# A change to a kernel

A Trainium2 kernel in Tile for eight cores. Each change is traced through the code before it is run; then its result is given, and at the end why.

## The reference

~~~python
import jax, jax.numpy as jnp
from jax import lax
import numpy as np
D_MODEL = 1024
BATCH = 1
SEQ = 1024
DEPTH = 2
N_HEADS = D_MODEL // 128
QK_NOPE_DIM = 64
QK_ROPE_DIM = 32
QK_HEAD_DIM = QK_NOPE_DIM + QK_ROPE_DIM
V_HEAD_DIM = 64
ATTN_WIDTH = N_HEADS * V_HEAD_DIM
Q_LORA_RANK = D_MODEL // 4
KV_LORA_RANK = D_MODEL // 4
ROPE_THETA = 10000.0
Q_BLOCK = 128
FOURIER_WIDTH = D_MODEL // 2
FOURIER_GROUP_DIM = 128
N_FOURIER_GROUPS = FOURIER_WIDTH // FOURIER_GROUP_DIM
N_BRANCHES = 2
NORM_EPS = 1e-6
IN_WIDTH = (Q_LORA_RANK + KV_LORA_RANK + QK_ROPE_DIM + ATTN_WIDTH
            + 2 * FOURIER_WIDTH + N_BRANCHES * D_MODEL)
kernel_name = "hybrid_mla_fourier_gated_encoder"
def _rms_norm(x, g):
    xf = x.astype(jnp.float32)
    y = xf * lax.rsqrt(jnp.mean(xf * xf, axis=-1, keepdims=True) + NORM_EPS)
    return (y * g.astype(jnp.float32)).astype(x.dtype)
def _rope_tables(seq_len, dtype):
    half = QK_ROPE_DIM // 2
    inv_freq = ROPE_THETA ** (-jnp.arange(half, dtype=jnp.float32) / half)
    pos = jnp.arange(seq_len, dtype=jnp.float32)
    ang = pos[:, None] * inv_freq[None, :]
    return jnp.cos(ang).astype(dtype), jnp.sin(ang).astype(dtype)
def _apply_rope(x, cos, sin):
    half = QK_ROPE_DIM // 2
    x1, x2 = x[..., :half], x[..., half:]
    c, s = cos[:, None, :], sin[:, None, :]
    return jnp.concatenate([x1 * c - x2 * s, x2 * c + x1 * s], axis=-1)
def _split_in(p):
    sizes = [Q_LORA_RANK, KV_LORA_RANK, QK_ROPE_DIM, ATTN_WIDTH,
             FOURIER_WIDTH, FOURIER_WIDTH, D_MODEL]
    idx = []
    acc = 0
    for s in sizes:
        acc += s
        idx.append(acc)
    return jnp.split(p, idx, axis=-1)
def _bidirectional_attention(q, k, v):
    b, h, s, dk = q.shape
    nb = s // Q_BLOCK
    scale = QK_HEAD_DIM ** -0.5
    qb = q.reshape(b, h, nb, Q_BLOCK, dk).transpose(2, 0, 1, 3, 4)
    def one_block(q_blk):
        sc = jnp.einsum('bhqd,bhkd->bhqk', q_blk, k).astype(jnp.float32) * scale
        p = jax.nn.softmax(sc, axis=-1)
        return jnp.einsum('bhqk,bhkd->bhqd', p.astype(v.dtype), v)
    o = lax.map(one_block, qb)
    return o.transpose(1, 2, 0, 3, 4).reshape(b, h, s, V_HEAD_DIM)
def _mla_branch(c_q, c_kv, k_pe, q_latent_g, kv_latent_g, w_uq, w_ukv,
                q_head_g, k_head_g, cos, sin):
    b, s, _ = c_q.shape
    q = (_rms_norm(c_q, q_latent_g) @ w_uq).reshape(b, s, N_HEADS, QK_HEAD_DIM)
    kv = (_rms_norm(c_kv, kv_latent_g) @ w_ukv).reshape(b, s, N_HEADS, QK_NOPE_DIM + V_HEAD_DIM)
    k_nope, v = kv[..., :QK_NOPE_DIM], kv[..., QK_NOPE_DIM:]
    k_pe_h = jnp.broadcast_to(k_pe[:, :, None, :], (b, s, N_HEADS, QK_ROPE_DIM))
    k = jnp.concatenate([k_nope, k_pe_h], axis=-1)
    q = _rms_norm(q, q_head_g)
    k = _rms_norm(k, k_head_g)
    q = jnp.concatenate([q[..., :QK_NOPE_DIM], _apply_rope(q[..., QK_NOPE_DIM:], cos, sin)], axis=-1)
    k = jnp.concatenate([k[..., :QK_NOPE_DIM], _apply_rope(k[..., QK_NOPE_DIM:], cos, sin)], axis=-1)
    o = _bidirectional_attention(q.transpose(0, 2, 1, 3), k.transpose(0, 2, 1, 3),
                                 v.transpose(0, 2, 1, 3))
    return o.transpose(0, 2, 1, 3).reshape(b, s, ATTN_WIDTH)
def _fourier_branch(u):
    b, s, _ = u.shape
    ug = u.astype(jnp.float32).reshape(b, s, N_FOURIER_GROUPS, FOURIER_GROUP_DIM)
    f = jnp.real(jnp.fft.fft2(ug, axes=(1, 3), norm='ortho'))
    return f.reshape(b, s, FOURIER_WIDTH).astype(u.dtype)
def setup_float32(seed: int = 0) -> dict:
    key = jax.random.key(0)
    ks = jax.random.split(key, 14)
    L, D = DEPTH, D_MODEL
    def nrm(k, shape, fan_in):
        return jax.random.normal(k, shape, jnp.float32) * fan_in ** -0.5
    def gain(k, shape):
        return 1.0 + 0.05 * jax.random.normal(k, shape, jnp.float32)
    return {
        "x": jax.random.normal(ks[0], (BATCH, SEQ, D), jnp.float32),
        "norm_g": gain(ks[1], (L, D)),
        "w_in": nrm(ks[2], (L, D, IN_WIDTH), D),
        "q_latent_g": gain(ks[3], (L, Q_LORA_RANK)),
        "kv_latent_g": gain(ks[4], (L, KV_LORA_RANK)),
        "w_uq": nrm(ks[5], (L, Q_LORA_RANK, N_HEADS * QK_HEAD_DIM), Q_LORA_RANK),
        "w_ukv": nrm(ks[6], (L, KV_LORA_RANK, N_HEADS * (QK_NOPE_DIM + V_HEAD_DIM)), KV_LORA_RANK),
        "q_head_g": gain(ks[7], (L, QK_HEAD_DIM)),
        "k_head_g": gain(ks[8], (L, QK_HEAD_DIM)),
        "w_attn_proj": nrm(ks[9], (L, ATTN_WIDTH, D), ATTN_WIDTH),
        "w_fourier_proj": nrm(ks[10], (L, FOURIER_WIDTH, D), FOURIER_WIDTH),
        "b_merge": 0.1 * jax.random.normal(ks[11], (L, N_BRANCHES, D), jnp.float32),
        "w_out": nrm(ks[12], (L, D, D), D) * (2 * DEPTH) ** -0.5,
    }
def reference_float32(x, norm_g, w_in, q_latent_g, kv_latent_g, w_uq, w_ukv, q_head_g,
              k_head_g, w_attn_proj, w_fourier_proj, b_merge, w_out):
    _, s, _ = x.shape
    cos, sin = _rope_tables(s, x.dtype)
    for l in range(DEPTH):
        h = _rms_norm(x, norm_g[l])
        p = h @ w_in[l]
        c_q, c_kv, k_pe, z_a, u_f, z_f, g_a, g_f = _split_in(p)
        o_a = _mla_branch(c_q, c_kv, k_pe, q_latent_g[l], kv_latent_g[l], w_uq[l], w_ukv[l],
                          q_head_g[l], k_head_g[l], cos, sin)
        y_a = (o_a * jax.nn.silu(z_a)) @ w_attn_proj[l]
        y_f = (_fourier_branch(u_f) * jax.nn.silu(z_f)) @ w_fourier_proj[l]
        m = (jax.nn.sigmoid(g_a + b_merge[l, 0]) * y_a
             + jax.nn.sigmoid(g_f + b_merge[l, 1]) * y_f)
        x = x + m @ w_out[l]
    return x
_drawn_inputs = setup_float32
def setup_float32(seed=0):
    import zlib
    import numpy as np
    out = dict(_drawn_inputs(seed))
    spreads = {}
    factors = {'norm_g': 4.523,
     'q_latent_g': 8.0,
     'kv_latent_g': 8.0,
     'w_uq': 3.629,
     'w_ukv': 3.277,
     'q_head_g': 8.0,
     'k_head_g': 8.0,
     'w_attn_proj': 3.274,
     'b_merge': 8.0}
    for name, (base, spread) in spreads.items():
        noise = np.random.default_rng([zlib.crc32(name.encode()), seed]).standard_normal(out[name].shape)
        drawn = base * np.exp(spread * noise) if base else spread * noise
        out[name] = __import__('jax').numpy.asarray(drawn.astype(out[name].dtype))
    for name, factor in factors.items():
        out[name] = (out[name] * factor).astype(out[name].dtype)
    return out
def setup_inputs():
    return {k: jnp.asarray(v).astype(jnp.bfloat16) for k, v in setup_float32(0).items()}
def reference(**inputs):
    out = reference_float32(**{k: v.astype(jnp.float32) for k, v in inputs.items()})
    return jax.tree.map(lambda v: v.astype(jnp.bfloat16), out)
~~~

## The kernel

This version passes the check below. Parts that the changes do not touch are left out, as marked.

~~~python
from collections import deque
import numpy as np
from concourse import mybir
import concourse.bass as bass
BF = mybir.dt.bfloat16
F32 = mybir.dt.float32
F16 = mybir.dt.float16
FR = mybir.dt.float32r
AF = mybir.ActivationFunctionType
OP = mybir.AluOpType
AX = mybir.AxisListType
GROUPS = [list(range(8))]
EPS = 1e-6
QK_SCALE = 96.0 ** -0.5
def input_shard_spec():
    return {}
def _tables():
    n = np.arange(128)
    t1 = np.zeros((128, 8, 16, 2))
    for r in range(8):
        k2 = r + 8 * np.arange(16)
        a = 2 * np.pi * np.outer(n, k2) / 128
        t1[:, r, :, 0] = np.cos(a)
        t1[:, r, :, 1] = -np.sin(a)
    t1 = t1.reshape(128, 256) / np.sqrt(128)
    a = 2 * np.pi * np.outer(n, n) / 128
    c, s = np.cos(a) / np.sqrt(128), np.sin(a) / np.sqrt(128)
    t2 = np.concatenate([c, -s, s, c], axis=1)
    tw = np.zeros((8, 128, 2, 128))
    for pid in range(8):
        for j1 in range(8):
            for q in range(16):
                k = pid + 8 * q + 128 * np.arange(8)
                th = 2 * np.pi * j1 * k / 1024
                cols = q + 16 * np.arange(8)
                tw[pid, j1 * 16 + q, 0, cols] = np.cos(th)
                tw[pid, j1 * 16 + q, 1, cols] = np.sin(th)
    tw *= 0.5 / np.sqrt(8)
    inv = 10000.0 ** (-np.arange(16) / 16.0)
    cs = np.zeros((8, 128, 64))
    for pid in range(8):
        ang = ((8 * n + pid)[:, None] * inv[None]).astype(np.float64)
        cs[pid] = np.concatenate([np.cos(ang), np.cos(ang), np.sin(ang), np.sin(ang)], axis=1)
    eye = np.eye(128)
    t16 = np.concatenate([t1, t2], axis=1).astype(np.float16)
    e32 = eye.astype(np.float32)
    return t16, tw.reshape(8, 128, 256).astype(np.float16), cs.astype(np.float32), e32
def kernel(tc, ins, outs):
    nc = tc.nc
    T16, TW, CS, E32 = _tables()
    t16_d = nc.inline_tensor(T16, name="t16_c")
    tw_d = nc.inline_tensor(TW, name="tw_c")
    cs_d = nc.inline_tensor(CS, name="cs_c")
    e32_d = nc.inline_tensor(E32, name="e32_c")
    pid = nc.sync.partition_id()
    ACT, DVE, POOL, PE = nc.scalar, nc.vector, nc.gpsimd, nc.tensor
# ... lines 57 to 63 left out
    ):
        def psW(name, shape=(128, 512), dt=F32):
            return pp.tile(list(shape), dt, name=name, tag="W", bufs=2)
        def psS(name, shape=(128, 512), dt=F32):
            return pp.tile(list(shape), dt, name=name, tag="S", bufs=2)
        def psT(name, shape=(128, 512), dt=F32):
            return pp.tile(list(shape), dt, name=name, tag="T", bufs=2)
        def psO(name, shape=(128, 512), dt=F32):
            return pp.tile(list(shape), dt, name=name, tag="O", bufs=2)
        ACT.preload_act_table_set("natural_log_exp_and_others")
        xrow = cst.tile([128, 1024], BF, name="xrow")
# ... lines 75 to 78 left out
        e32 = cst.tile([128, 128], F32, name="e32")
        ACT.dma_start(out=e32[:], in_=e32_d[:, :])
        vec = cst.tile([48, 128], BF, name="vec")
        ACT.dma_start(out=vec[0:16, :], in_=ins["norm_g"].rearrange("l (k p) -> (l k) p", p=128))
        ACT.dma_start(out=vec[16:48, :], in_=ins["b_merge"].rearrange("l b (k p) -> (l b k) p", p=128))
        vec2 = cst.tile([4, 96], BF, name="vec2")
        ACT.dma_start(out=vec2[0:2, :], in_=ins["q_head_g"][:, :])
        ACT.dma_start(out=vec2[2:4, :], in_=ins["k_head_g"][:, :])
        gh = cst.tile([128, 2, 2, 32], BF, name="gh")
        ACT.dma_start(out=gh[:, 0, :, :], in_=ins["q_head_g"][:, 64:96].unsqueeze(0).broadcast_to([128, 2, 32]))
        ACT.dma_start(out=gh[:, 1, :, :], in_=ins["k_head_g"][:, 64:96].unsqueeze(0).broadcast_to([128, 2, 32]))
        W = [{}, {}]
        def load_lat(l):
            w = W[l]["lat"] = wp.tile([128, 8, 544], BF, name="w_lat")
            src = ins["w_in"][l].rearrange("(k p) c -> p k c", p=128)
            for i in range(8):
                nc.sync.dma_start(out=w[:, i, :], in_=src[:, i, 0:544])
        def load_up(l):
            w = W[l]["ukv"] = wp.tile([128, 2, 1024], BF, name="w_ukv")
            src = ins["w_ukv"][l].rearrange("(k p) c -> p k c", p=128)
            for i in range(2):
                nc.sync.dma_start(out=w[:, i, :], in_=src[:, i, :])
            w = W[l]["uq"] = wp.tile([128, 2, 768], BF, name="w_uq")
            src = ins["w_uq"][l].rearrange("(k p) c -> p k c", p=128)
            for i in range(2):
                nc.sync.dma_start(out=w[:, i, :], in_=src[:, i, :])
# ... lines 105 to 107 left out
        def load_ring(l, nm):
            if nm in ("fp", "ap"):
                w = wgp.tile([128, 4, 1024], BF, name="w_" + nm, tag="g")
# ... lines 111 to 114 left out
            else:
                w = wgp.tile([128, 8, 512], BF, name="w_" + nm, tag="g")
# ... lines 117 to 120 left out
            W[l][nm] = w
        def refill(done=0):
            ring["free"] += done
            while ring["next"] < len(items) and ring["free"] > 0:
                if items[ring["next"]] == (1, "u"):
                    load_lat(1)
                    load_up(1)
                load_ring(*items[ring["next"]])
                ring["next"] += 1
                ring["free"] -= 1
        load_lat(0)
        gl = cst.tile([128, 2, 512], BF, name="gl")
        for l in range(2):
            ACT.dma_start(out=gl[:, l, 0:256], in_=ins["q_latent_g"][l:l + 1, :].broadcast_to([128, 256]))
            ACT.dma_start(out=gl[:, l, 256:512], in_=ins["kv_latent_g"][l:l + 1, :].broadcast_to([128, 256]))
        cs = cst.tile([128, 64], F32, name="cs")
        nc.sync.dma_start(out=cs[:], in_=cs_d[bass.ds(pid, 1)].rearrange("o r d -> (o r) d"))
        load_up(0)
        t16 = cst.tile([128, 768], F16, name="t16")
        ACT.dma_start(out=t16[:], in_=t16_d[:, :])
        tw = cst.tile([128, 256], F16, name="tw")
        nc.sync.dma_start(out=tw[:], in_=tw_d[bass.ds(pid, 1)].rearrange("o r d -> (o r) d"))
# ... lines 143 to 146 left out
        idb = cst.tile([128, 128], BF, name="idb")
        DVE.tensor_copy(idb[:], e32[:])
        idr = cst.tile([128, 128], FR, name="idr")
        DVE.tensor_copy(idr[:], e32[:])
        id2r = cst.tile([128, 128], FR, name="id2r")
        DVE.tensor_scalar_mul(id2r[:], e32[:], 2.0)
        negi = cst.tile([128, 128], BF, name="negi")
        DVE.tensor_scalar_mul(negi[:], e32[:], -1.0)
        onesb = cst.tile([128, 2], BF, name="onesb")
        DVE.memset(onesb[:], 1.0)
        ones16 = cst.tile([128, 128], F16, name="ones16")
        POOL.memset(ones16[:], 1.0)
        epst = cst.tile([128, 1], F32, name="epst")
        POOL.memset(epst[:], EPS)
        nmp = cst.tile([128, 8, 128], BF, name="nmp")
        POOL.memset(nmp[:], 0.0)
        va = cst.tile([128, 8, 128], F16, name="va")
        POOL.memset(va[:, :, 64:128], 2.0)
        recvK = cst.tile([128, 8, 128], FR, name="recvK")
        recvQ = [cst.tile([128, 8, 64], FR, name="recvQ%d" % h) for h in range(2)]
        recvO = [cst.tile([64, 8, 64], F16, name="recvO%d" % h) for h in range(2)]
        recvFV = cst.tile([128, 8, 16, 12], F16, name="recvFV")
        DVE.tensor_copy(recvK[96:97, :, :], ones16[96:97, :].unsqueeze(1).broadcast_to([1, 8, 128]))
        x_ps = psS("x_ps", (128, 8, 128), BF)
        for k in range(8):
            PE.transpose(x_ps[:, k, :], xrow[:, 128 * k:128 * k + 128], idb[:])
        vT_ps = psT("vT_ps", (128, 1024), BF)
        PE.transpose(vT_ps[:, 0:48], vec[:, :], idb[0:48, 0:48])
        vT = cst.tile([128, 48], F32, name="vT")
        DVE.tensor_copy(vT[:], vT_ps[:, 0:48])
        hb = cst.tile([128, 32], F32, name="hb")
        DVE.tensor_scalar_mul(hb[:], vT[:, 16:48], 0.5)
        xT = sb.tile([128, 8, 128], F32, name="xT", bufs=2)
        filler = deque()
        def fill(n=1):
            for _ in range(n):
                if filler:
                    filler.popleft()()
        tabs = []
        def head_tables():
            h_ps = psT("h_ps", (128, 1024), BF)
            PE.transpose(h_ps[0:96, 0:4], vec2[:, :], idb[0:4, 0:4])
            hg = cst.tile([96, 4], F32, name="hg")
            DVE.tensor_copy(hg[:], h_ps[0:96, 0:4])
            gqk = cst.tile([96, 2], F32, name="gqk")
            DVE.memset(gqk[64:96, :], 1.0)
            DVE.tensor_tensor(gqk[0:64, :], hg[0:64, 0:2], hg[0:64, 2:4], op=OP.mult)
            for l in range(2):
                tq = cst.tile([128, 64], F32, name="tq_%d" % l)
                tk = cst.tile([128, 64], F32, name="tk_%d" % l)
                for i in range(2):
                    POOL.tensor_tensor(tk[:, 32 * i:32 * i + 32], cs[:, 32 * i:32 * i + 32], gh[:, 1, l, :], op=OP.mult)
                    POOL.tensor_tensor(tq[:, 32 * i:32 * i + 32], cs[:, 32 * i:32 * i + 32], gh[:, 0, l, :], op=OP.mult)
                tabs.append((gqk, tq, tk))
        with tc.manual_schedule(engines={mybir.EngineType.PE, mybir.EngineType.Activation}):
            for l in range(2):
                w = W[l]
                gT = vT[:, 8 * l:8 * l + 8]
                hi = sb.tile([128, 8, 128], BF, name="hi")
                lo = sb.tile([128, 8, 128], BF, name="lo")
                sq = sb.tile([128, 8, 128], BF, name="sq")
                lat = psO("lat")
                kp = psO("kp")
                def lat_mm(k):
                    for part, src in enumerate((hi, lo)):
                        st, sp = part == 0 and k == 0, part == 1 and k == 7
                        PE.matmul(lat[:, :], src[:, k, :], w["lat"][:, k, 0:512], start=st, stop=sp)
                        PE.matmul(kp[:, 0:32], src[:, k, :], w["lat"][:, k, 512:544], start=st, stop=sp)
                def scale_x(k, src):
                    ACT.activation(hi[:, k, :], src, AF.Copy, scale=gT[:, k:k + 1])
                    DVE.scalar_tensor_tensor(lo[:, k, :], src, gT[:, k:k + 1], hi[:, k, :], op0=OP.mult, op1=OP.subtract)
                if l == 0:
                    for k in range(8):
                        scale_x(k, x_ps[:, k, :])
                        if k % 4 == 3:
                            DVE.tensor_copy(xT[:, k - 3:k + 1, :], x_ps[:, k - 3:k + 1, :])
                            POOL.tensor_tensor(sq[:, k - 3:k + 1, :], xT[:, k - 3:k + 1, :], xT[:, k - 3:k + 1, :], op=OP.mult)
                    for k in range(8):
                        lat_mm(k)
                    head_tables()
                else:
                    xn = sb.tile([128, 8, 128], F32, name="xT", bufs=2)
                    for k in range(8 + 2):
# ... lines 230 to 240 left out
                        if k >= 2:
                            lat_mm(k - 2)
                    xT = xn
                    ACT.preload_act_table_set("natural_log_exp_and_others")
                gqk, tq, tk = tabs[l]
                xg = sb.tile([128, 4, 128], F32, name="xg")
                for k in range(4, 8):
                    POOL.tensor_scalar_mul(xg[:, k - 4, :], xT[:, k, :], gT[:, k:k + 1])
                st = sb.tile([128, 16], F32, name="st", bufs=2)
                ms = psW("ms")
                for k in range(8):
                    PE.matmul(ms[:, 0:2], sq[:, k, :], onesb[:], start=k == 0, stop=k == 7)
                cg = sb.tile([128, 512], F32, name="cg")
                chi = sb.tile([128, 512], BF, name="chi")
                clo = sb.tile([128, 512], BF, name="clo")
                scr = sb.tile([128, 768], F32, name="scr")
                KV, QL = slice(256, 512), slice(0, 256)
# ... lines 258 to 263 left out
                cT = sb.tile([128, 8, 128], BF, name="cT")
# ... lines 265 to 269 left out
                ACT.activation(st[:, 0:1], ms[:, 0:1], AF.Ln, scale=1.0 / 1024, bias=epst[:])
                ACT.activation(st[:, 1:2], st[:, 0:1], AF.Exp, scale=-0.5)
                DVE.tensor_scalar(st[:, 2:3], ms[:, 0:1], EPS / 1024, EPS * EPS, op0=OP.mult, op1=OP.add)
                ACT.activation(scr[:, 0:256], lat[:, KV], AF.Square, accum_out=st[:, 3:4])
                ACT.activation(scr[:, 256:512], lat[:, QL], AF.Square, accum_out=st[:, 4:5])
                dg = sb.tile([128, 128], F16, name="dg")
                POOL.tensor_scalar_mul(dg[:], e32[:], st[:, 1:2])
                kpe = sb.tile([128, 32], F32, name="kpe")
# ... lines 278 to 281 left out
                sqp = sb.tile([128, 32], F32, name="sqp")
# ... lines 283 to 287 left out
                rb_ps = psO("rb_ps")
                PE.matmul(rb_ps[:, 0:128], ones16[:], dg[:], start=True, stop=True)
                rb = sb.tile([128, 128], F32, name="rb")
                ACT.copy(rb[:], rb_ps[:, 0:128])
# ... lines 292 to 298 left out
                hn = sb.tile([128, 8, 128], F16, name="hn")
                POOL.tensor_scalar(st[:, 9:10], st[:, 4:5], 1.0 / 256, st[:, 2:3], op0=OP.mult, op1=OP.add)
                POOL.tensor_scalar_mul(st[:, 9:10], st[:, 9:10], EPS)
                kA = sb.tile([128, 32], F32, name="kA")
                kB = sb.tile([128, 32], F32, name="kB")
# ... lines 304 to 307 left out
                for k in range(4):
                    DVE.scalar_tensor_tensor(hn[:, k, :], xT[:, k, :], gT[:, k:k + 1], rb[:], op0=OP.mult, op1=OP.mult)
                for k in range(4, 8):
                    POOL.tensor_tensor(hn[:, k, :], xg[:, k - 4, :], rb[:], op=OP.mult)
                ssh = sb.tile([128, 48], F32, name="ssh", bufs=2)
                sqk = sb.tile([128, 512], F32, name="sqk")
# ... lines 314 to 316 left out
                qA = sb.tile([128, 8, 32], F32, name="qA")
                qB = sb.tile([128, 8, 32], F32, name="qB")
                qh_ = [q_ps[b][:, 0:384].rearrange("p (h c) -> p h c", c=96) for b in range(2)]
                for b in range(2):
                    ACT.activation(scr[:, 384 * b:384 * b + 384], q_ps[b][:, 0:384], AF.Square)
                    if b == 0:
# ... lines 323 to 325 left out
                    if b == 0:
                        rk = ssh[:, 24:32]
                        DVE.tensor_scalar_mul(ssh[:, 40:48], rk, st[:, 6:7])
                        kn = sb.tile([128, 8, 96], FR, name="kn")
# ... lines 330 to 335 left out
                ACT.activation(ssh[:, 16:24], ssh[:, 8:16], AF.Ln, scale=1.0 / 96, bias=st[:, 9:10])
                ACT.activation(ssh[:, 32:40], ssh[:, 16:24], AF.Exp, scale=-0.5)
                rq = ssh[:, 32:40]
                sendFV = sb.tile([128, 8, 16, 12], F16, name="sendFV")
                sendK = sb.tile([128, 8, 128], FR, name="sendK")
                sendQ = sb.tile([128, 2, 8, 64], FR, name="sendQ")
                for b in range(2):
                    DVE.tensor_tensor(qA[:, 4 * b:4 * b + 4, :], qh_[b][:, :, 64:96], tq[:, 0:32].unsqueeze(1).broadcast_to([128, 4, 32]), op=OP.mult)
                    DVE.tensor_tensor(qB[:, 4 * b:4 * b + 4, :], qh_[b][:, :, 64:96], tq[:, 32:64].unsqueeze(1).broadcast_to([128, 4, 32]), op=OP.mult)
                DVE.tensor_tensor(qA[:, :, 0:16], qA[:, :, 0:16], qB[:, :, 16:32], op=OP.subtract)
                DVE.tensor_tensor(qA[:, :, 16:32], qA[:, :, 16:32], qB[:, :, 0:16], op=OP.add)
                qn = sb.tile([128, 8, 96], FR, name="qn")
                for b in range(2):
                    DVE.tensor_tensor(qn[:, 4 * b:4 * b + 4, 0:64], qh_[b][:, :, 0:64], rq[:, 4 * b:4 * b + 4].unsqueeze(2).broadcast_to([128, 4, 64]), op=OP.mult)
                    DVE.tensor_tensor(qn[:, 4 * b:4 * b + 4, 64:96], qA[:, 4 * b:4 * b + 4, :], rq[:, 4 * b:4 * b + 4].unsqueeze(2).broadcast_to([128, 4, 32]), op=OP.mult)
                ACT.activation(sendFV[:, :, :, 8:12], v_ps[:, :].rearrange("p (h c i) -> p h c i", c=16, i=4), AF.Copy, scale=st[:, 6:7])
                us = sb.tile([128, 512], F16, name="us")
# ... lines 353 to 356 left out
                ACT.copy(us[:], u_ps[:, :])
                def head_T(src, b, evac):
                    t_ps = psT("t_ps", (128, 4, 128), FR)
                    for i in range(4):
                        PE.transpose(t_ps[0:96, i, :], src[:, 4 * b + i, :], idr[:])
                    evac(t_ps[0:96, :, :].bitcast(F32))
                head_T(kn, 0, lambda p: ACT.copy(sendK[0:96, 0:4, :], p))
                head_T(kn, 1, lambda p: DVE.tensor_copy(sendK[0:96, 4:8, :], p))
                with tc.collective(replica_groups=GROUPS, shared_outs=[recvK[:]], sems=1, stream="k") as cc:
                    (rv,) = cc.sems
                    inc = cc.remote_dma_broadcast_einops(recvK[0:96], sendK[0:96], remote_sem=rv, rearrange="R p S f -> S p R f")
                    cc.wait_inc(rv, inc, acquire=[recvK[0:96]])
                def four1(b):
                    a_ps = psW("a_ps")
                    for i in range(2):
                        PE.matmul(a_ps[:, 256 * i:256 * i + 256], us[:, 128 * (2 * b + i):128 * (2 * b + i) + 128], T1, start=True, stop=True)
                    for i in range(2):
                        g_ = 2 * b + i
                        ACT.copy(sendFV[:, :, :, 2 * g_:2 * g_ + 2], a_ps[:, 256 * i:256 * i + 256].rearrange("p (r c i) -> p r c i", r=8, i=2))
# ... lines 376 to 391 left out
                zs = {nm: sb.tile([128, 4, 128], F16, name="zs_" + nm) for nm in ("zf", "za")}
                tg = [sb.tile([128, 512], F16, name="tg%d" % j) for j in range(4)]
                mf = sb.tile([128, 2, 512], F32, name="mf")
                fz = sb.tile([128, 4, 128], F16, name="fz")
                gs = sb.tile([128, 4, 256], F16, name="gs")
                cur = {}
                def z_unit(nm, c, l=l, w=w, hn=hn, zs=zs, cur=cur):
                    if c == 0:
                        cur["z"] = psW("z_ps")
                    z_ps = cur["z"]
                    for k in range(8):
                        PE.matmul(z_ps[:, 128 * c:128 * c + 128], w[nm][:, k, 128 * c:128 * c + 128], hn[:, k, :], start=k == 0, stop=k == 7)
                    if c == 3:
                        refill(1)
                        tz = sb.tile([128, 512], F16, name="tz", bufs=2)
                        ACT.activation(tz[:], z_ps[:, :], AF.Tanh, scale=0.5)
                        DVE.scalar_tensor_tensor(zs[nm][:].rearrange("p c r -> p (c r)"), tz[:], 1.0, z_ps[:, :], op0=OP.add, op1=OP.mult)
                def g_unit(j, c, l=l, w=w, hn=hn, tg=tg, cur=cur):
                    if c == 0:
                        cur["g"] = psW("gp")
                    gp = cur["g"]
                    for k in range(8):
                        PE.matmul(gp[:, 128 * c:128 * c + 128], w["g%d" % j][:, k, 128 * c:128 * c + 128], hn[:, k, :], start=k == 0, stop=k == 7)
                    bi = 16 * l + (8, 12, 0, 4)[j] + c
                    ACT.activation(tg[j][:, 128 * c:128 * c + 128], gp[:, 128 * c:128 * c + 128], AF.Tanh, scale=0.5, bias=hb[:, bi:bi + 1])
                    if c == 3:
                        refill(1)
                def f2_unit(b, gs=gs):
                    g_ps = psW("g_ps")
                    for i in range(2):
                        for ri, tab in ((0, T2re), (1, T2im)):
                            PE.matmul(g_ps[:, 256 * i:256 * i + 256], recvFV[:].rearrange("p s c i -> p (s c) i")[:, :, 2 * (2 * b + i) + ri], tab,
                                      start=ri == 0, stop=ri == 1)
                    DVE.tensor_copy(gs[:, 2 * b:2 * b + 2, :], g_ps[:, :].rearrange("p (g c) -> p g c", g=2))
                def f3_unit(gs=gs, fz=fz, zs=zs):
                    f_ps = psW("f_ps")
                    for g_ in range(4):
                        for ri in range(2):
                            PE.matmul(f_ps[:, 128 * g_:128 * g_ + 128], gs[:, g_, 128 * ri:128 * ri + 128], tw[:, 128 * ri:128 * ri + 128], start=ri == 0, stop=ri == 1)
                    DVE.tensor_tensor(fz[:].rearrange("p c r -> p (c r)"), f_ps[:, :], zs["zf"][:].rearrange("p c r -> p (c r)"), op=OP.mult)
                def y_unit(j, c2, w=w, fz=fz, tg=tg, mf=mf, cur=cur):
                    if c2 == 0:
                        cur["y"] = psW("yf_ps")
                    y_ps = cur["y"]
                    for c in (2 * c2, 2 * c2 + 1):
                        for k in range(4):
                            PE.matmul(y_ps[:, 128 * c:128 * c + 128], w["fp"][:, k, 512 * j + 128 * c:512 * j + 128 * c + 128], fz[:, k, :], start=k == 0, stop=k == 3)
                    if c2 == 1:
                        if j == 1:
                            refill(1)
                        DVE.scalar_tensor_tensor(mf[:, j, :], tg[j][:], 1.0, y_ps[:, :], op0=OP.add, op1=OP.mult)
# ... lines 443 to 460 left out
                mx = sb.tile([128, 8, 2], F32, name="mx", bufs=2)
                sendO = sb.tile([64, 2, 8, 64], F16, name="sendO")
                def pass1(t, hf):
                    s_ps = psS("s_ps")
                    q_t = recvQ[t // 4][0:96, 2 * (t % 4):2 * (t % 4) + 2, :]
                    PE.matmul(s_ps[:, :], q_t, recvK[0:96, 4 * hf:4 * hf + 4, :], start=True, stop=True)
                    DVE.reduce_max(mx[:, t, hf:hf + 1], s_ps[:, :], axis=AX.X)
                def rowmax(qd):
                    ts_ = slice(2 * qd, 2 * qd + 2)
                    DVE.tensor_reduce(nmp[:, ts_, 96:97], mx[:, ts_, :], axis=AX.X, op=OP.max)
                    m_ps = psT("m_ps")
                    for i in range(2):
                        PE.matmul(m_ps[:, 128 * i:128 * i + 128], nmp[:, 2 * qd + i, :], negi[:], start=True, stop=True)
                    c0 = 4 * (qd % 2)
                    ACT.copy(recvQ[qd // 2][96:97, c0:c0 + 4, :], m_ps[96:97, 0:256].rearrange("p (t r) -> p t r", t=4))
# ... lines 476 to 479 left out
                for qd in range(4):
# ... lines 481 to 484 left out
                    def pv(p, o_ps=o_ps, pts=pts):
                        for i in range(2):
                            kt = 2 * p + i
                            PE.matmul(o_ps[:, 0:256], va[:, kt, :], pts[p][:, 256 * i:256 * i + 256], start=kt == 0, stop=kt == 7)
                    for p in range(4):
# ... lines 490 to 492 left out
                        pt = ptp.tile([128, 512], F16, name="pt")
# ... lines 494 to 503 left out
                    rec = sb.tile([64, 256], F32, name="rec", bufs=2)
                    DVE.reciprocal(rec[:], o_ps[64:128, 0:256])
                    DVE.tensor_tensor(sendO[:, h, c0:c0 + 4, :], o_ps[0:64, 0:256].rearrange("p (t r) -> p t r", t=4), rec[:].rearrange("p (t r) -> p t r", t=4), op=OP.mult)
# ... lines 507 to 511 left out
                if l == 1:
                    xr = sb.tile([128, 8, 128], FR, name="xr", tag="sendK")
# ... lines 514 to 520 left out
                oz = sb.tile([128, 4, 128], F16, name="oz")
# ... lines 522 to 525 left out
                mT = sb.tile([128, 8, 128], F16, name="mT")
                for j in range(2):
# ... lines 528 to 533 left out
                    ma = sb.tile([128, 512], F32, name="ma", bufs=2)
# ... lines 535 to 538 left out
                if l == 1:
                    for j in range(2):
                        for k in range(8):
                            PE.matmul(f_out[j][:, :], mT[:, k, :], w["o%d" % j][:, k, :], start=False, stop=k == 7, skip_group_check=True)
                        so = sb.tile([128, 512], BF, name="so", bufs=2)
                        ACT.activation(so[:], f_out[j][:, :], AF.Copy, scale=0.5)
                        ga = wgp.tile([128, 8, 512], BF, name="ga", tag="g")
# ... lines 546 to 552 left out
~~~

## The check

Each version is built for the chip and then run in the instruction-level simulator with its race detector on. The run must end, and the outputs must be finite and agree with the reference within bounds. A version can fail by a data race, a semaphore race, a deadlock, NaN or inf, wrong values, a read of memory that it has not written, or a refusal by the build. The simulator fills memory that was never written with NaN and refuses most reads of bytes that still belong to an earlier tile. Tile gives a tile its slot at its first write; tiles of one tag take their slots in the order in which the code first writes them, while other ready work may be reordered; a deadlock over slots is found when the kernel is built.

## Change 1, to the kernel above

~~~diff
--- before.py
+++ after.py
@@ -44,13 +44,13 @@
     eye = np.eye(128)
     t16 = np.concatenate([t1, t2], axis=1).astype(np.float16)
     e32 = eye.astype(np.float32)
-    return t16, tw.reshape(8, 128, 256).astype(np.float16), cs.astype(np.float32), e32
+    ctw = np.concatenate([cs.astype(np.float32).view(np.float16).reshape(8, 128, 128), tw.reshape(8, 128, 256).astype(np.float16)], axis=2)
+    return t16, ctw, e32
 def kernel(tc, ins, outs):
     nc = tc.nc
-    T16, TW, CS, E32 = _tables()
+    T16, CTW, E32 = _tables()
     t16_d = nc.inline_tensor(T16, name="t16_c")
-    tw_d = nc.inline_tensor(TW, name="tw_c")
-    cs_d = nc.inline_tensor(CS, name="cs_c")
+    ctw_d = nc.inline_tensor(CTW, name="ctw_c")
     e32_d = nc.inline_tensor(E32, name="e32_c")
     pid = nc.sync.partition_id()
     ACT, DVE, POOL, PE = nc.scalar, nc.vector, nc.gpsimd, nc.tensor
@@ -84,9 +84,9 @@
         vec2 = cst.tile([4, 96], BF, name="vec2")
         ACT.dma_start(out=vec2[0:2, :], in_=ins["q_head_g"][:, :])
         ACT.dma_start(out=vec2[2:4, :], in_=ins["k_head_g"][:, :])
-        gh = cst.tile([128, 2, 2, 32], BF, name="gh")
-        ACT.dma_start(out=gh[:, 0, :, :], in_=ins["q_head_g"][:, 64:96].unsqueeze(0).broadcast_to([128, 2, 32]))
-        ACT.dma_start(out=gh[:, 1, :, :], in_=ins["k_head_g"][:, 64:96].unsqueeze(0).broadcast_to([128, 2, 32]))
+        vec3 = cst.tile([4, 256], BF, name="vec3")
+        ACT.dma_start(out=vec3[0:2, :], in_=ins["q_latent_g"][:, :])
+        ACT.dma_start(out=vec3[2:4, :], in_=ins["kv_latent_g"][:, :])
         W = [{}, {}]
         def load_lat(l):
             w = W[l]["lat"] = wp.tile([128, 8, 544], BF, name="w_lat")
@@ -129,17 +129,13 @@
                 ring["next"] += 1
                 ring["free"] -= 1
         load_lat(0)
-        gl = cst.tile([128, 2, 512], BF, name="gl")
-        for l in range(2):
-            ACT.dma_start(out=gl[:, l, 0:256], in_=ins["q_latent_g"][l:l + 1, :].broadcast_to([128, 256]))
-            ACT.dma_start(out=gl[:, l, 256:512], in_=ins["kv_latent_g"][l:l + 1, :].broadcast_to([128, 256]))
-        cs = cst.tile([128, 64], F32, name="cs")
-        nc.sync.dma_start(out=cs[:], in_=cs_d[bass.ds(pid, 1)].rearrange("o r d -> (o r) d"))
         load_up(0)
+        ctw = cst.tile([128, 384], F16, name="ctw")
+        nc.sync.dma_start(out=ctw[:], in_=ctw_d[bass.ds(pid, 1)].rearrange("o r d -> (o r) d"))
+        cs = ctw[:, 0:128].bitcast(F32)
+        tw = ctw[:, 128:384]
         t16 = cst.tile([128, 768], F16, name="t16")
-        ACT.dma_start(out=t16[:], in_=t16_d[:, :])
-        tw = cst.tile([128, 256], F16, name="tw")
-        nc.sync.dma_start(out=tw[:], in_=tw_d[bass.ds(pid, 1)].rearrange("o r d -> (o r) d"))
+        nc.sync.dma_start(out=t16[:], in_=t16_d[:, :])
         refill()
         T1 = t16[:, 0:256]
         T2re = t16[:, 256:512]
@@ -160,16 +156,20 @@
         POOL.memset(epst[:], EPS)
         nmp = cst.tile([128, 8, 128], BF, name="nmp")
         POOL.memset(nmp[:], 0.0)
-        va = cst.tile([128, 8, 128], F16, name="va")
-        POOL.memset(va[:, :, 64:128], 2.0)
+        va = cst.tile([128, 8, 66], F16, name="va")
+        POOL.memset(va[:, :, 64:66], 2.0)
+        idh = cst.tile([128, 128], F16, name="idh")
+        DVE.tensor_copy(idh[:], e32[:])
         recvK = cst.tile([128, 8, 128], FR, name="recvK")
         recvQ = [cst.tile([128, 8, 64], FR, name="recvQ%d" % h) for h in range(2)]
         recvO = [cst.tile([64, 8, 64], F16, name="recvO%d" % h) for h in range(2)]
         recvFV = cst.tile([128, 8, 16, 12], F16, name="recvFV")
         DVE.tensor_copy(recvK[96:97, :, :], ones16[96:97, :].unsqueeze(1).broadcast_to([1, 8, 128]))
-        x_ps = psS("x_ps", (128, 8, 128), BF)
-        for k in range(8):
-            PE.transpose(x_ps[:, k, :], xrow[:, 128 * k:128 * k + 128], idb[:])
+        warm = cst.tile([128, 512], BF, name="warm")
+        DVE.memset(warm[:], 0.0)
+        wm_ps = psO("wm_ps")
+        for i in range(10):
+            PE.matmul(wm_ps[:, :], warm[:, 0:128], warm[:], start=True, stop=True)
         vT_ps = psT("vT_ps", (128, 1024), BF)
         PE.transpose(vT_ps[:, 0:48], vec[:, :], idb[0:48, 0:48])
         vT = cst.tile([128, 48], F32, name="vT")
@@ -177,12 +177,24 @@
         hb = cst.tile([128, 32], F32, name="hb")
         DVE.tensor_scalar_mul(hb[:], vT[:, 16:48], 0.5)
         xT = sb.tile([128, 8, 128], F32, name="xT", bufs=2)
+        for h in range(2):
+            x_ps = psS("x_ps", (128, 4, 128), BF)
+            for k in range(4):
+                PE.transpose(x_ps[:, k, :], xrow[:, 512 * h + 128 * k:512 * h + 128 * k + 128], idb[:])
+            (DVE.tensor_copy if h == 0 else ACT.copy)(xT[:, 4 * h:4 * h + 4, :], x_ps[:, :, :])
         filler = deque()
         def fill(n=1):
             for _ in range(n):
                 if filler:
                     filler.popleft()()
         tabs = []
+        gl = cst.tile([128, 2, 512], BF, name="gl")
+        gh = cst.tile([128, 4, 32], BF, name="gh")
+        def latent_gain(l, eng):
+            g_ps = psW("gl_ps")
+            for i in range(2):
+                PE.matmul(g_ps[:, 256 * i:256 * i + 256], idb[0:4, 2 * i + l:2 * i + l + 1].broadcast_to([4, 128]), vec3[:, :], start=True, stop=True)
+            eng(gl[:, l, :], g_ps[:, :])
         def head_tables():
             h_ps = psT("h_ps", (128, 1024), BF)
             PE.transpose(h_ps[0:96, 0:4], vec2[:, :], idb[0:4, 0:4])
@@ -191,12 +203,16 @@
             gqk = cst.tile([96, 2], F32, name="gqk")
             DVE.memset(gqk[64:96, :], 1.0)
             DVE.tensor_tensor(gqk[0:64, :], hg[0:64, 0:2], hg[0:64, 2:4], op=OP.mult)
+            b_ps = psT("b_ps")
+            for i in range(4):
+                PE.matmul(b_ps[:, 32 * i:32 * i + 32], idb[0:4, i:i + 1].broadcast_to([4, 128]), vec2[:, 64:96], start=True, stop=True)
+            DVE.tensor_copy(gh[:], b_ps[:, 0:128].rearrange("p (a c) -> p a c", c=32))
             for l in range(2):
                 tq = cst.tile([128, 64], F32, name="tq_%d" % l)
                 tk = cst.tile([128, 64], F32, name="tk_%d" % l)
                 for i in range(2):
-                    POOL.tensor_tensor(tk[:, 32 * i:32 * i + 32], cs[:, 32 * i:32 * i + 32], gh[:, 1, l, :], op=OP.mult)
-                    POOL.tensor_tensor(tq[:, 32 * i:32 * i + 32], cs[:, 32 * i:32 * i + 32], gh[:, 0, l, :], op=OP.mult)
+                    POOL.tensor_tensor(tk[:, 32 * i:32 * i + 32], cs[:, 32 * i:32 * i + 32], gh[:, 2 + l, :], op=OP.mult)
+                    POOL.tensor_tensor(tq[:, 32 * i:32 * i + 32], cs[:, 32 * i:32 * i + 32], gh[:, l, :], op=OP.mult)
                 tabs.append((gqk, tq, tk))
         with tc.manual_schedule(engines={mybir.EngineType.PE, mybir.EngineType.Activation}):
             for l in range(2):
@@ -207,6 +223,16 @@
                 sq = sb.tile([128, 8, 128], BF, name="sq")
                 lat = psO("lat")
                 kp = psO("kp")
+                st = sb.tile([128, 16], F32, name="st", bufs=2)
+                dg = sb.tile([128, 128], F16, name="dg")
+                def row_stats():
+                    ms = psW("ms")
+                    for k in range(8):
+                        PE.matmul(ms[:, 0:2], sq[:, k, :], onesb[:], start=k == 0, stop=k == 7)
+                    ACT.activation(st[:, 0:1], ms[:, 0:1], AF.Ln, scale=1.0 / 1024, bias=epst[:])
+                    ACT.activation(st[:, 1:2], st[:, 0:1], AF.Exp, scale=-0.5)
+                    DVE.tensor_scalar(st[:, 2:3], ms[:, 0:1], EPS / 1024, EPS * EPS, op0=OP.mult, op1=OP.add)
+                    DVE.tensor_scalar_mul(dg[:], e32[:], st[:, 1:2])
                 def lat_mm(k):
                     for part, src in enumerate((hi, lo)):
                         st, sp = part == 0 and k == 0, part == 1 and k == 7
@@ -216,14 +242,18 @@
                     ACT.activation(hi[:, k, :], src, AF.Copy, scale=gT[:, k:k + 1])
                     DVE.scalar_tensor_tensor(lo[:, k, :], src, gT[:, k:k + 1], hi[:, k, :], op0=OP.mult, op1=OP.subtract)
                 if l == 0:
-                    for k in range(8):
-                        scale_x(k, x_ps[:, k, :])
-                        if k % 4 == 3:
-                            DVE.tensor_copy(xT[:, k - 3:k + 1, :], x_ps[:, k - 3:k + 1, :])
-                            POOL.tensor_tensor(sq[:, k - 3:k + 1, :], xT[:, k - 3:k + 1, :], xT[:, k - 3:k + 1, :], op=OP.mult)
-                    for k in range(8):
+                    for h in range(2):
+                        for k in range(4 * h, 4 * h + 4):
+                            scale_x(k, xT[:, k, :])
+                        POOL.tensor_tensor(sq[:, 4 * h:4 * h + 4, :], xT[:, 4 * h:4 * h + 4, :], xT[:, 4 * h:4 * h + 4, :], op=OP.mult)
+                    for k in range(4):
                         lat_mm(k)
+                    latent_gain(0, ACT.copy)
                     head_tables()
+                    for k in range(4, 7):
+                        lat_mm(k)
+                    row_stats()
+                    lat_mm(7)
                 else:
                     xn = sb.tile([128, 8, 128], F32, name="xT", bufs=2)
                     for k in range(8 + 2):
@@ -238,18 +268,18 @@
                             DVE.scalar_tensor_tensor(xn[:, k, :], x_ps2[:, 128 * c:128 * c + 128], 0.5, xT[:, k, :], op0=OP.mult, op1=OP.add)
                             scale_x(k, xn[:, k, :])
                             POOL.tensor_tensor(sq[:, k, :], xn[:, k, :], xn[:, k, :], op=OP.mult)
+                            if k == 7:
+                                ACT.preload_act_table_set("natural_log_exp_and_others")
                         if k >= 2:
+                            if k == 9:
+                                row_stats()
                             lat_mm(k - 2)
                     xT = xn
-                    ACT.preload_act_table_set("natural_log_exp_and_others")
                 gqk, tq, tk = tabs[l]
-                xg = sb.tile([128, 4, 128], F32, name="xg")
-                for k in range(4, 8):
-                    POOL.tensor_scalar_mul(xg[:, k - 4, :], xT[:, k, :], gT[:, k:k + 1])
-                st = sb.tile([128, 16], F32, name="st", bufs=2)
-                ms = psW("ms")
-                for k in range(8):
-                    PE.matmul(ms[:, 0:2], sq[:, k, :], onesb[:], start=k == 0, stop=k == 7)
+                rb_ps = psW("rb_ps")
+                PE.matmul(rb_ps[:, 0:128], ones16[:], dg[:], start=True, stop=True)
+                rb = sb.tile([128, 128], F32, name="rb")
+                ACT.copy(rb[:], rb_ps[:, 0:128])
                 cg = sb.tile([128, 512], F32, name="cg")
                 chi = sb.tile([128, 512], BF, name="chi")
                 clo = sb.tile([128, 512], BF, name="clo")
@@ -267,13 +297,8 @@
                         for i in range(2):
                             PE.transpose(c_ps[:, 4 * n_ + 2 * j + i, :], src[:, s_.start + 128 * i:s_.start + 128 * i + 128], idb[:])
                     DVE.tensor_copy(cT[:, 4 * n_:4 * n_ + 4, :], c_ps[:, 4 * n_:4 * n_ + 4, :])
-                ACT.activation(st[:, 0:1], ms[:, 0:1], AF.Ln, scale=1.0 / 1024, bias=epst[:])
-                ACT.activation(st[:, 1:2], st[:, 0:1], AF.Exp, scale=-0.5)
-                DVE.tensor_scalar(st[:, 2:3], ms[:, 0:1], EPS / 1024, EPS * EPS, op0=OP.mult, op1=OP.add)
                 ACT.activation(scr[:, 0:256], lat[:, KV], AF.Square, accum_out=st[:, 3:4])
                 ACT.activation(scr[:, 256:512], lat[:, QL], AF.Square, accum_out=st[:, 4:5])
-                dg = sb.tile([128, 128], F16, name="dg")
-                POOL.tensor_scalar_mul(dg[:], e32[:], st[:, 1:2])
                 kpe = sb.tile([128, 32], F32, name="kpe")
                 ACT.activation(kpe[:], kp[:, 0:32], AF.Copy, scale=st[:, 1:2])
                 ACT.activation(st[:, 5:6], st[:, 3:4], AF.Ln, scale=1.0 / 256, bias=st[:, 2:3])
@@ -285,10 +310,6 @@
                 k_ps = psT("k_ps")
                 for i in range(4):
                     PE.matmul(k_ps[:, :], cT[:, i, :], ukv[:, i % 2, :, 0:64], start=i == 0, stop=i == 3)
-                rb_ps = psO("rb_ps")
-                PE.matmul(rb_ps[:, 0:128], ones16[:], dg[:], start=True, stop=True)
-                rb = sb.tile([128, 128], F32, name="rb")
-                ACT.copy(rb[:], rb_ps[:, 0:128])
                 q_ps = [psS("q_ps0"), psS("q_ps1")]
                 for b in range(2):
                     for i in range(4):
@@ -305,20 +326,24 @@
                 POOL.tensor_tensor(kB[:], kpe[:], tk[:, 32:64], op=OP.mult)
                 POOL.tensor_tensor(kA[:, 0:16], kA[:, 0:16], kB[:, 16:32], op=OP.subtract)
                 POOL.tensor_tensor(kA[:, 16:32], kA[:, 16:32], kB[:, 0:16], op=OP.add)
-                for k in range(4):
+                def hn_dve(k):
                     DVE.scalar_tensor_tensor(hn[:, k, :], xT[:, k, :], gT[:, k:k + 1], rb[:], op0=OP.mult, op1=OP.mult)
-                for k in range(4, 8):
-                    POOL.tensor_tensor(hn[:, k, :], xg[:, k - 4, :], rb[:], op=OP.mult)
+                for k in range(6):
+                    hn_dve(k)
                 ssh = sb.tile([128, 48], F32, name="ssh", bufs=2)
                 sqk = sb.tile([128, 512], F32, name="sqk")
                 ACT.activation(sqk[:], k_ps[:, :], AF.Square)
                 DVE.reduce_sum(ssh[:, 0:8], sqk[:].rearrange("p (h c) -> p h c", c=64), axis=AX.X)
                 DVE.tensor_scalar(ssh[:, 0:8], ssh[:, 0:8], st[:, 7:8], st[:, 8:9], op0=OP.mult, op1=OP.add)
+                for k in range(6, 8):
+                    hn_dve(k)
                 qA = sb.tile([128, 8, 32], F32, name="qA")
                 qB = sb.tile([128, 8, 32], F32, name="qB")
+                qp = sb.tile([128, 8, 32], F32, name="qp")
                 qh_ = [q_ps[b][:, 0:384].rearrange("p (h c) -> p h c", c=96) for b in range(2)]
                 for b in range(2):
                     ACT.activation(scr[:, 384 * b:384 * b + 384], q_ps[b][:, 0:384], AF.Square)
+                    ACT.copy(qp[:, 4 * b:4 * b + 4, :], qh_[b][:, :, 64:96])
                     if b == 0:
                         ACT.activation(ssh[:, 16:24], ssh[:, 0:8], AF.Ln, scale=1.0 / 96, bias=epst[:])
                         ACT.activation(ssh[:, 24:32], ssh[:, 16:24], AF.Exp, scale=-0.5)
@@ -333,21 +358,20 @@
                         POOL.tensor_tensor(
                             kn[:, :, 64:96], kA[:].unsqueeze(1).broadcast_to([128, 8, 32]),
                             rk.unsqueeze(2).broadcast_to([128, 8, 32]), op=OP.mult)
+                POOL.tensor_tensor(qA[:], qp[:], tq[:, 0:32].unsqueeze(1).broadcast_to([128, 8, 32]), op=OP.mult)
+                POOL.tensor_tensor(qB[:], qp[:], tq[:, 32:64].unsqueeze(1).broadcast_to([128, 8, 32]), op=OP.mult)
+                POOL.tensor_tensor(qA[:, :, 0:16], qA[:, :, 0:16], qB[:, :, 16:32], op=OP.subtract)
+                POOL.tensor_tensor(qA[:, :, 16:32], qA[:, :, 16:32], qB[:, :, 0:16], op=OP.add)
                 ACT.activation(ssh[:, 16:24], ssh[:, 8:16], AF.Ln, scale=1.0 / 96, bias=st[:, 9:10])
                 ACT.activation(ssh[:, 32:40], ssh[:, 16:24], AF.Exp, scale=-0.5)
                 rq = ssh[:, 32:40]
                 sendFV = sb.tile([128, 8, 16, 12], F16, name="sendFV")
                 sendK = sb.tile([128, 8, 128], FR, name="sendK")
                 sendQ = sb.tile([128, 2, 8, 64], FR, name="sendQ")
-                for b in range(2):
-                    DVE.tensor_tensor(qA[:, 4 * b:4 * b + 4, :], qh_[b][:, :, 64:96], tq[:, 0:32].unsqueeze(1).broadcast_to([128, 4, 32]), op=OP.mult)
-                    DVE.tensor_tensor(qB[:, 4 * b:4 * b + 4, :], qh_[b][:, :, 64:96], tq[:, 32:64].unsqueeze(1).broadcast_to([128, 4, 32]), op=OP.mult)
-                DVE.tensor_tensor(qA[:, :, 0:16], qA[:, :, 0:16], qB[:, :, 16:32], op=OP.subtract)
-                DVE.tensor_tensor(qA[:, :, 16:32], qA[:, :, 16:32], qB[:, :, 0:16], op=OP.add)
                 qn = sb.tile([128, 8, 96], FR, name="qn")
                 for b in range(2):
                     DVE.tensor_tensor(qn[:, 4 * b:4 * b + 4, 0:64], qh_[b][:, :, 0:64], rq[:, 4 * b:4 * b + 4].unsqueeze(2).broadcast_to([128, 4, 64]), op=OP.mult)
-                    DVE.tensor_tensor(qn[:, 4 * b:4 * b + 4, 64:96], qA[:, 4 * b:4 * b + 4, :], rq[:, 4 * b:4 * b + 4].unsqueeze(2).broadcast_to([128, 4, 32]), op=OP.mult)
+                    POOL.tensor_tensor(qn[:, 4 * b:4 * b + 4, 64:96], qA[:, 4 * b:4 * b + 4, :], rq[:, 4 * b:4 * b + 4].unsqueeze(2).broadcast_to([128, 4, 32]), op=OP.mult)
                 ACT.activation(sendFV[:, :, :, 8:12], v_ps[:, :].rearrange("p (h c i) -> p h c i", c=16, i=4), AF.Copy, scale=st[:, 6:7])
                 us = sb.tile([128, 512], F16, name="us")
                 u_ps = psW("u_ps")
@@ -485,7 +509,10 @@
                     def pv(p, o_ps=o_ps, pts=pts):
                         for i in range(2):
                             kt = 2 * p + i
-                            PE.matmul(o_ps[:, 0:256], va[:, kt, :], pts[p][:, 256 * i:256 * i + 256], start=kt == 0, stop=kt == 7)
+                            for t in range(2):
+                                PE.matmul(
+                                    o_ps[:, 128 * t:128 * t + 66], pts[p][:, 256 * i + 128 * t:256 * i + 128 * t + 128], va[:, kt, :],
+                                    start=kt == 0 and t == 0, stop=kt == 7, skip_group_check=True)
                     for p in range(4):
                         st_ps = psT("st_ps")
                         for i in range(2):
@@ -501,14 +528,22 @@
                         if p >= 1:
                             pv(p - 1)
                     pv(3)
-                    rec = sb.tile([64, 256], F32, name="rec", bufs=2)
-                    DVE.reciprocal(rec[:], o_ps[64:128, 0:256])
-                    DVE.tensor_tensor(sendO[:, h, c0:c0 + 4, :], o_ps[0:64, 0:256].rearrange("p (t r) -> p t r", t=4), rec[:].rearrange("p (t r) -> p t r", t=4), op=OP.mult)
+                    ov = o_ps[:, 0:256].rearrange("p (t c) -> p t c", t=2)
+                    rec = sb.tile([128, 2], F32, name="rec", bufs=2)
+                    DVE.reciprocal(rec[:], ov[:, :, 64])
+                    on = sb.tile([128, 2, 64], F16, name="on", bufs=2)
+                    DVE.tensor_tensor(on[:], ov[:, :, 0:64], rec[:].unsqueeze(2).broadcast_to([128, 2, 64]), op=OP.mult)
+                    oT_ps = psO("oT_ps", (64, 256), F16)
+                    for t in range(2):
+                        PE.transpose(oT_ps[:, 128 * t:128 * t + 128], on[:, t, :], idh[:])
+                    DVE.tensor_copy(sendO[:, h, c0:c0 + 4, :], oT_ps[:, :].rearrange("p (t r) -> p t r", t=4))
                     if qd % 2 == 1:
                         with tc.collective(replica_groups=GROUPS, shared_outs=[recvO[h][:]], sems=1, stream="o%d" % h) as cc:
                             (rv,) = cc.sems
                             inc = cc.remote_dma_broadcast_einops(recvO[h][:], sendO[:, h], remote_sem=rv, rearrange="R p S f -> S p R f")
                             cc.wait_inc(rv, inc, acquire=[recvO[h][:]])
+                if l == 0:
+                    latent_gain(1, ACT.copy)
                 if l == 1:
                     xr = sb.tile([128, 8, 128], FR, name="xr", tag="sendK")
                     POOL.tensor_copy(xr[:], xT[:])
~~~

### Trace

1. The hunks in order.
 - `_tables`: `cs` and `tw` become one fp16 array `ctw` of shape 8×128×384, with `cs` carried as raw fp32 bytes.
 - DMA loads: `vec3` [4,256] replaces the broadcast loads of `gl`, and those of `gh` are removed; `ctw` is one tile with two views; `t16` moves to the sync queue.
 - Constants: `va` shrinks to 66 columns; `idh` and `warm` are new; `wm_ps` takes tag O.
 - `x_ps`: two S tiles of four transposes each, copied to `xT` by DVE and ACT.
 - `latent_gain` (tag W) and `b_ps` (tag T) build `gl` and `gh` on PE.
 - `row_stats` moves `ms`, `st[:,0:3]` and `dg` earlier; the l=0 and l=1 loops call it before the last `lat_mm`; the table preload moves too.
 - `rb_ps` goes from O to W; `xg` is removed; `hn` is all DVE.
 - `qp` is copied by ACT, and the q rope moves to POOL.
 - `pv` swaps operands; `rec` is reshaped, and `on` and `oT_ps` (tag O) are new; `latent_gain(1)` runs at the end of layer 0.

2. Are the `ctw` bytes laid out as its readers expect? fp32 8×128×64 viewed as fp16 gives 8×128×128, and 128+256 = 384 columns. `cs = ctw[:, 0:128].bitcast(F32)` is 64 fp32 columns at byte 0; `tw = ctw[:, 128:384]` starts at byte 256. Readers use `cs[:, 32*i:32*i+32]` and `tw[:, 128*ri:128*ri+128]`, both inside. The DMA has fp16 on both sides, so it does not cast. Some low halves of the fp32 cosines, read as fp16, are NaN patterns. No arithmetic reads them as fp16: POOL takes the F32 view and PE takes only columns 128 on. What remains is a checker that examines values by a DMA's dtype; no printed line shows one.

3. Does `latent_gain` pick the right rows? `vec3` rows 0 and 1 are q for l=0,1; rows 2 and 3 are kv. The stationary operand `idb[0:4, 2*i+l:2*i+l+1].broadcast_to([4,128])` has K=4 and M=128, with a one only in row 2i+l. For l=0: i=0 gives row 0, i=1 gives row 2. For l=1: rows 1 and 3. The outputs fill columns 0:256 and 256:512, 512 fp32, one bank. The second `start=True` clears bits, not data, as the Trainium skill's PSUM page says. The products are exact in bf16.

4. `gh` by the same method: `vec2` rows are q0, q1, k0, k1. `gh[:, 2 + l, :]` is k and `gh[:, l, :]` is q, the same pairing as the removed indices. `b_ps` columns 0:128 are written by the four matmuls before `DVE.tensor_copy(gh[:], ...)`.

5. Is `gl` written before each read? `latent_gain(0, ACT.copy)` fills `gl[:,0,:]` inside the layer-0 loop before the `cg` part; `latent_gain(1, ACT.copy)` fills `gl[:,1,:]` at the end of layer 0. The gain consumers are in left-out lines after these points. A filler could hold one open W tile at the second call; W has two slots and `gl_ps` needs one, released after its ACT copy.

6. Does the name `st` clash? `lat_mm` binds `st, sp` locally, while `row_stats` never assigns `st` and takes the tile from `kernel`. The tile is now created before the calls, and `sq`, `onesb`, `epst` and `e32` exist by then.

7. PE and ACT order at l=0. PE: `lat_mm` 0–3, gain matmuls, head tables, `lat_mm` 4–6, eight `ms` matmuls, `lat_mm(7)`, `rb_ps`. ACT: the eight `hi` copies, gain copy, Ln, Exp, `rb` copy. `ms` needs POOL's `sq` and the constant `onesb`; Ln needs `ms`; DVE's `dg` needs Exp; `rb_ps` needs `dg`. Every wait points backward, so no cycle forms. The lat/kp groups stay open across `ms`, which is in another bank.

8. At l=1, `row_stats` at k=9 follows the k=7 trip, where `sq[:,7,:]` was issued. `preload_act_table_set` at k==7 precedes the Ln. Earlier ACT calls there are Copy, which the Trainium skill's activation page lists as filler in every set.

9. Tag O at the start: `wm_ps`, `lat`, `kp` on two slots. `wm_ps` has no reader and is free after its tenth matmul, so `kp` can follow. `warm` is memset in full.

10. `x_ps`: each half uses 4×128 bf16, 1 KiB. h=0 transposes xrow columns 0:512, h=1 512:1024; `xT` gets 0:4 and 4:8. `scale_x` now reads fp32 `xT`, holding the same bf16 values. All eight slices have a writer.

11. `hn_dve`: k=0–5, then 6–7; all eight are written as xT·gT·rb, the product that `xg` formed.

12. q rope: ACT reads PSUM `qh_` into SBUF `qp`, four heads per b. POOL's operands `qp`, `tq`, `qA`, `qB` and `rq` are SBUF, legal for an engine without PSUM. The subtraction of `qA[:,:,0:16]` and the addition match the removed DVE lines. Those lines and `qn` agree on shapes [128,8,32] and [128,4,32].

13. `pv`: lhsT `pts[p][:, 256*i+128*t : +128]` is keys×queries, rhs `va[:, kt, :]` keys×66, output 128 queries×66 at columns 128t. Does the single start lose a sum? kt=0,t=0 clears the bank's bits and overwrites 0:66. kt=0,t=1 has start False and finds bits clear on 128:194, so overwrites. kt=1 to 7 accumulate both, the first idiom the PSUM page describes. kt=3 touches the same columns with no clear; kt=7 ends.

14. Who writes `va`? The memset covers 64:66; columns 0:64 come from a left-out line. The memset narrowed from 64:128 and the value is still 2.0, so `ov[:,:,64]` is twice the sum and the half scale is kept. The pad columns 66:128 of each half are not read.

15. Evacuation: `rec` [128,2], `on` [128,2,64] F16; DVE has one PSUM input in each op. `PE.transpose(oT_ps[:,128t:128t+128], on[:,t,:], idh[:])` gives 64×128 fp16, same dtype in and out, unit step and even length. Query index 128t+m splits into (t=4, r=64) exactly as the earlier 256 columns did, and `sendO` gets the same order.

16. Can O deadlock with `oT_ps`? Assuming O holds `o_ps` (its line is left out), order is o0, oT0, o1, oT1. o1 needs o0's slot, whose readers `rec` and `on` precede oT0; oT1 needs oT0, read by the copy to `sendO`. Each release depends only on earlier work. The `on` wait stalls PE behind DVE, which needs only finished `pv` results.

17. Weighing: no certain fault found. The riskiest new access is the shared bank in `pv`, closed by `start=kt == 0 and t == 0`. Residual risks are the fp16 view of fp32 bytes and unseen tag users. The forecast is a pass.

Verdict before the run: it passes the check (chance of passing: 77 in 100).

### Result

The version produced NaN or inf.

~~~text
concourse.bass_interp.WorkerFailure: Worker process crashed during simulation: 1 (exit code 1), 2 (exit code 1), 3 (exit code 1), 4 (exit code 1), 5 (exit code 1), 6 (exit code 1), 7 (exit code 1), 8 (exit code 1)
Worker 1 raised bass_rust.NonfiniteError: ctw_c has 322 nan elements, 0.6551106770833333%
(The other workers' errors are in this exception's `raised`, and on stderr.)
~~~

## Trying a fix

Step 2 names this residue. The message's 322 NaN among 49152 values (0.655 %) is one core's 128×384 fp16 slice of `ctw_c`; worker 1 raised it. A repair that keeps the packing can carry both tables in a dtype under which every packed word is finite.

~~~diff
--- before.py
+++ after.py
@@ -45,5 +45,5 @@
     t16 = np.concatenate([t1, t2], axis=1).astype(np.float16)
     e32 = eye.astype(np.float32)
-    ctw = np.concatenate([cs.astype(np.float32).view(np.float16).reshape(8, 128, 128), tw.reshape(8, 128, 256).astype(np.float16)], axis=2)
+    ctw = np.concatenate([cs.astype(np.float32), tw.reshape(8, 128, 256).astype(np.float16).view(np.float32)], axis=2)
     return t16, ctw, e32
 def kernel(tc, ins, outs):
@@ -131,8 +131,8 @@
         load_lat(0)
         load_up(0)
-        ctw = cst.tile([128, 384], F16, name="ctw")
+        ctw = cst.tile([128, 192], F32, name="ctw")
         nc.sync.dma_start(out=ctw[:], in_=ctw_d[bass.ds(pid, 1)].rearrange("o r d -> (o r) d"))
-        cs = ctw[:, 0:128].bitcast(F32)
-        tw = ctw[:, 128:384]
+        cs = ctw[:, 0:64]
+        tw = ctw[:, 64:192].bitcast(F16)
         t16 = cst.tile([128, 768], F16, name="t16")
         nc.sync.dma_start(out=t16[:], in_=t16_d[:, :])
~~~

A finite fp16 value never has five exponent bits set, so as the high half of an fp32 word it cannot fill the eight exponent bits: no packed word is NaN or inf. The row stays 768 bytes, 64 + 128 fp32 columns, with one DMA. New risks are the narrowing bitcast and words that read as fp32 subnormals, which a byte copy keeps. The early stop may also have hidden a fault in the later hunks. A pass is likelier. Chance of passing: 79 in 100.

The patched version passed the check.

The run confirms that the check accepts both tables when the packed constant is declared fp32; the patched version was not run on a chip. The bytes, their offsets and each reader's values are those of the failing version, so the patch only quiets the check. It gives up nothing of the change: one array and one DMA remain. The other hunks passed together with it, and none was tested alone.

## Why change 1 failed

The message fits the simulator's rule: it examines what a DMA reads, in the dtype of the view through which it is read, and refuses NaN patterns; here the DMA reads `ctw_d` as fp16 with no bitcast, although no arithmetic reads those bytes as fp16. Before the change, `cs_c` was declared fp32 and `tw_c` fp16, so each table was examined in the dtype to which it had been cast, and both were finite. After it, the low half of each fp32 cosine or sine stood as an fp16 element of its own.

On a chip (not run) the DMA has fp16 on both sides and does not cast, POOL reads the columns through `bitcast(F32)`, and PE reads only columns 128 onward, so only the checker objects.

The trace in hindsight. Step 2 met the fault and set it aside. It wrote that "Some low halves of the fp32 cosines, read as fp16, are NaN patterns", then left only a checker that examines values by dtype, of which "no printed line shows one". That treated the absence of a printed rule as reassurance, while the check itself lists "NaN or inf" among its failures. A count was available: per core there are 128·64 = 8192 low halves, of which about one in 32 has all exponent bits set if the bits are evenly spread, roughly 256. NaN patterns in the declared dtype were therefore near certain, and only the checker's reading of them was open. Step 17 listed "the fp16 view of fp32 bytes" as a residual risk, yet called the shared bank in `pv` the riskiest new access; the fp16 view should have ranked first. The patched version keeps that shared bank and passes.

To carry over. When constants of two dtypes are packed into one tensor, check that the bytes are finite under the view of each reader, the loading DMA included: fp32 data that a DMA reads as fp16 can hold NaN patterns, which this simulator refuses.
